# A change to a kernel

A Trainium2 kernel in raw Bass. Each change is traced through the code before it is run; then its result is given, and at the end why.

## The inputs

From the reference program:

~~~python
D_MODEL = 1024
BATCH = 1
SEQ = 512
DEPTH = 1
D_MIX = D_MODEL
D_RG = D_MIX // 2
D_SC = D_MIX - D_RG
RG_HEADS = 8
RG_HEAD_DIM = D_RG // RG_HEADS
RG_CONV = 4
RG_C = 8.0
SC_GROUPS = 8
SC_CONV = 3
D_IN_PROJ = 2 * D_RG + 3 * D_SC
N_GROUPS = 4
EXPERTS_PER_GROUP = 8
N_EXPERTS = N_GROUPS * EXPERTS_PER_GROUP
TOP_K = 2
D_EXPERT = D_MODEL // 4
LN_EPS = 1e-5
DEEPNORM_ALPHA = (2 * DEPTH) ** 0.25
DEEPNORM_BETA = (8 * DEPTH) ** -0.25
kernel_name = "hymba_rglru_shortconv_hmoe_deepnorm"
_drawn_inputs = setup_inputs
def setup_inputs(seed: int = 0) -> dict:
    key = jax.random.key(seed)
    ks = jax.random.split(key, 24)
    f32 = jnp.float32
    nrm = lambda k, shape, scale: jax.random.normal(k, shape, f32) * scale
    x = jax.random.normal(ks[0], (BATCH, SEQ, D_MODEL), f32)
    w_in = nrm(ks[1], (D_MODEL, D_IN_PROJ), D_MODEL ** -0.5)
    rg_conv_w = nrm(ks[2], (RG_CONV, D_RG), RG_CONV ** -0.5)
    rg_conv_b = nrm(ks[3], (D_RG,), 0.02)
    rg_gate_a_w = nrm(ks[4], (RG_HEADS, RG_HEAD_DIM, RG_HEAD_DIM), RG_HEAD_DIM ** -0.5)
    rg_gate_a_b = nrm(ks[5], (D_RG,), 0.02)
    rg_gate_x_w = nrm(ks[6], (RG_HEADS, RG_HEAD_DIM, RG_HEAD_DIM), RG_HEAD_DIM ** -0.5)
    rg_gate_x_b = nrm(ks[7], (D_RG,), 0.02)
    u = jax.random.uniform(ks[8], (D_RG,), f32, 0.9, 0.999)
    sq = u ** (1.0 / RG_C)
    rg_lambda = jnp.log(sq) - jnp.log1p(-sq)
    sc_conv_w = nrm(ks[9], (SC_CONV, D_SC), SC_CONV ** -0.5)
    w_out = nrm(ks[10], (D_MIX, D_MODEL), D_MIX ** -0.5) * DEEPNORM_BETA
    ln1_g = 1.0 + nrm(ks[11], (D_MODEL,), 0.02)
    ln1_b = nrm(ks[12], (D_MODEL,), 0.02)
    router_group_w = nrm(ks[13], (D_MODEL, N_GROUPS), D_MODEL ** -0.5)
    router_group_b = nrm(ks[14], (N_GROUPS,), 0.01)
    router_expert_w = nrm(ks[15], (D_MODEL, N_EXPERTS), D_MODEL ** -0.5)
    router_expert_b = nrm(ks[16], (N_EXPERTS,), 0.01)
    exp_w_gate = nrm(ks[17], (N_EXPERTS, D_MODEL, D_EXPERT), D_MODEL ** -0.5)
    exp_w_up = nrm(ks[18], (N_EXPERTS, D_MODEL, D_EXPERT), D_MODEL ** -0.5)
    exp_w_down = nrm(ks[19], (N_EXPERTS, D_EXPERT, D_MODEL), D_EXPERT ** -0.5) * DEEPNORM_BETA
    ln2_g = 1.0 + nrm(ks[20], (D_MODEL,), 0.02)
    ln2_b = nrm(ks[21], (D_MODEL,), 0.02)
    return {"x": x, "w_in": w_in, "rg_conv_w": rg_conv_w, "rg_conv_b": rg_conv_b,
            "rg_gate_a_w": rg_gate_a_w, "rg_gate_a_b": rg_gate_a_b,
            "rg_gate_x_w": rg_gate_x_w, "rg_gate_x_b": rg_gate_x_b,
            "rg_lambda": rg_lambda, "sc_conv_w": sc_conv_w, "w_out": w_out,
            "ln1_g": ln1_g, "ln1_b": ln1_b,
            "router_group_w": router_group_w, "router_group_b": router_group_b,
            "router_expert_w": router_expert_w, "router_expert_b": router_expert_b,
            "exp_w_gate": exp_w_gate, "exp_w_up": exp_w_up, "exp_w_down": exp_w_down,
            "ln2_g": ln2_g, "ln2_b": ln2_b}
def setup_inputs(seed=0):
    import zlib
    import numpy as np
    out = dict(_drawn_inputs(seed))
    spreads = {}
    factors = {'rg_gate_a_b': 36.758,
     'rg_gate_x_b': 35.302,
     'router_group_b': 18.269,
     'router_expert_b': 8.0,
     'ln2_g': 8.72,
     'ln2_b': 8.116}
    for name, (base, spread) in spreads.items():
        noise = np.random.default_rng([zlib.crc32(name.encode()), seed]).standard_normal(out[name].shape)
        drawn = base * np.exp(spread * noise) if base else spread * noise
        out[name] = __import__('jax').numpy.asarray(drawn.astype(out[name].dtype))
    for name, factor in factors.items():
        out[name] = (out[name] * factor).astype(out[name].dtype)
    return out
~~~

## The kernel

This version passes the check below. Parts that the changes do not touch are left out, as marked.

~~~python
from contextlib import ExitStack
import concourse.bass as bass
from concourse import mybir
F32 = mybir.dt.float32
F32R = mybir.dt.float32r
BF16 = mybir.dt.bfloat16
F16 = mybir.dt.float16
U32 = mybir.dt.uint32
I32 = mybir.dt.int32
ALU = mybir.AluOpType
ACT = mybir.ActivationFunctionType
AX = mybir.AxisListType.X
P = 128
BLOCK = 64
RING = 6
DN_FIRST = RING + 1
GU_FIRST = RING + 2
ROWS = 2
TOP_K = 2
RG_C = 8.0
LN_EPS = 1e-5
ALPHA = 2.0 ** 0.25
FAR = 1e30
RNE = 12582912.0
NO_ROW = 4096.0
WARM_UP_START = 14
WARM_UP_COUNTS = 37
WARM_UP_TURNED = 5
WARM_UP_FIRST = 8
WARM_UP_EXPERTS = 4
LOG_TERMS = 9
PIECES = 4
# ... lines 33 to 36 left out
):
    _, T, D = x.shape
    RG_TAPS, D_RG = rg_conv_w.shape
    SC_TAPS, D_SC = sc_conv_w.shape
    N_GROUPS = router_group_w.shape[1]
    N_EXP, _, F = exp_w_gate.shape
    PER_GROUP = N_EXP // N_GROUPS
    NR = N_GROUPS + N_EXP
    TT = T // P
    KT = D // P
    CT = D_RG // P
    H = D // 2
    CHUNK = 2048
    WCOLS = CHUNK // KT
    N_IN = 5 * D_RG // WCOLS
    N_OUT = D * D // P // CHUNK
    N_CHUNKS = N_IN + N_OUT
    HL = 3
    PER_BLOCK = D_RG // WCOLS
    MAX_OVER = TOP_K * T // BLOCK
    ITEMS = N_EXP + MAX_OVER
    assert T == 512 and D == 1024 and D_RG == D_SC == 512 and F == 256 and N_OUT == 4
    PARAMS = RG_TAPS + 4 + SC_TAPS
    P_RGW, P_RGB, P_AB, P_XB, P_LAM, P_SCW = 0, RG_TAPS, RG_TAPS + 1, RG_TAPS + 2, RG_TAPS + 3, RG_TAPS + 4
    with ExitStack() as ctx:
        base = -(-nc.sbuf_base // 64) * 64
        place = [base]
        def at(name, shape, dt, offset):
            return nc.alloc_sbuf_tensor_at(name, shape, dt, offset=offset)
        def sb(name, shape, dt=F32):
            n = 4 if dt != BF16 else 2
            for s in shape[1:]:
                n *= s
            t = at(name, shape, dt, place[0])
            place[0] += -(-n // 32) * 32
            return t
        ident = sb("ident", [P, P])
        tri = sb("tri", [P, P], BF16)
# ... lines 75 to 138 left out
        gelu_g = at("gelu_g", [P, CT, T], F32, shared)
        h1T = [at(f"h1T{b}", [P, KT, P], F32, shared + 4096 * b) for b in range(2)]
        shared_y = shared + 8192
        assert place[0] - shared_y >= 8192
        ring = place[0]
        SLOT = 24576
        wgu = [at(f"wgu{s}", [P, 2, KT, F], F32, ring + s * SLOT) for s in range(RING)]
        wdn = [at(f"wdn{s}", [P, 2, D], F32, ring + s * SLOT + 16384) for s in range(RING)]
        spare = ring + RING * SLOT
        wgu.append(at("wgu_spare", [P, 2, KT, F], F32, spare))
        wgu.append(wgu_first)
        wdn.append(wdn_first)
        assert spare + 16384 <= nc.sbuf_usable_end, (spare, nc.sbuf_usable_end)
        raw = [at(f"raw{b}", [P, CHUNK], F32, spare + 8192 * b) for b in range(2)]
        xT_hi = at("xT_hi", [P, KT, T], F32R, ring)
        xT_lo = at("xT_lo", [P, KT, T], F32R, ring + 16384)
        chan = ring + 32768
        PAD = RG_TAPS - 1
        rg_pad = [at(f"rg_pad{j}", [P, PAD + T], F32, chan + 2080 * j) for j in range(CT)]
        assert 2080 * CT <= 8320
        chan += 8320
        sc_c = [at(f"sc_c{j}", [P, T], F32, chan - 8320 + 2080 * j) for j in range(CT)]
        conv = [at(f"conv{j}", [P, T], F32, chan + 2080 * j) for j in range(CT)]
        sc_pad = [at(f"sc_pad{j}", [P, SC_TAPS - 1 + T], F32, chan + 2080 * j) for j in range(CT)]
        chan += 8320
# ... lines 164 to 170 left out
        chan += 3 * 2048
        assert chan <= ring + 3 * SLOT
        w_hi = [at(f"w_hi{b}", [P, CHUNK], F32R, ring + (3 + b) * SLOT) for b in range(HL)]
        w_lo = [at(f"w_lo{b}", [P, CHUNK], F32R, ring + (3 + b) * SLOT + 8192) for b in range(HL)]
        w_hi = [w_hi[c % HL] for c in range(N_CHUNKS - 1)] + [at("w_hi_last", [P, CHUNK], F32R, spare + 8192 * (N_CHUNKS % 2))]
        w_lo = [w_lo[c % HL] for c in range(N_CHUNKS - 1)] + [at("w_lo_last", [P, CHUNK], F32R, spare + 8192 * (1 - N_CHUNKS % 2))]
        Y3 = 3
        y_first = at("y_first", [P, Y3, SLOT // 4], F32R, ring + 3 * SLOT)
        y_rest = at("y_rest", [P, 2 * KT * P], F32R, shared_y)
        y_base = ring + 5 * SLOT + 16384
        def y_cols(lo, k, skip):
            c = skip + (lo * KT + k) * P
            return slice(c, c + P)
        def y_tiles(lo, k):
            return y_first[:, :, y_cols(lo, k, 4096)], y_rest[:, y_cols(lo, k, 0)]
        def y_tile(lo, k, t):
            return y_first[:, t, y_cols(lo, k, 4096)] if t < Y3 else y_rest[:, y_cols(lo, k, 0)]
        def by_tiles(src):
            return src[:, 0:Y3 * P].rearrange("p (t n) -> p t n", t=Y3), src[:, Y3 * P:]
        par_rows = at("par_rows", [PARAMS, D_RG], F32, shared)
        iota_i = at("iota_i", [P, 120], I32, y_base + 4096)
# ... lines 192 to 200 left out
        NP = TOP_K * TT
# ... lines 202 to 215 left out
        over_cmp = at("over_cmp", [1, MAX_OVER, N_EXP], F16, route + 3072)
        assert wr_place + NP * BLOCK * 2 <= wr_place + KT * NR * 4
        DVE_ADDED = 1
        def z_of(t, h):
            return pair_y[t][1][:, h * H:(h + 1) * H] if t < DVE_ADDED else psum[2 * t + h][:, :]
        h1_rows = nc.dram_tensor("h1_rows", (2 * T, H), F32, kind="Internal").ap()
        y_pairs = nc.dram_tensor("y_pairs", (2 * TOP_K * T, H), F32, kind="Internal").ap()
        psum = [ctx.enter_context(nc.psum_tensor(f"bank{b}", [P, 512], F32)) for b in range(8)]
        def sem(name):
            return ctx.enter_context(nc.semaphore(name))
        params_in = sem("params_in")
        gates_in = sem("gates_in")
        x_in = [sem(f"x_in{q}") for q in range(PIECES)]
        raw_in = [sem(f"raw_in{b}") for b in range(2)]
        raw_first = [sem(f"raw_first{q}") for q in range(PIECES)]
        ln1_in = sem("ln1_in")
        ln2_in = sem("ln2_in")
        router_in = sem("router_in")
        gu_in = [sem(f"gu_in{s}") for s in range(GU_FIRST)]
        dn_in = [sem(f"dn_in{s}") for s in range(DN_FIRST)]
        over_gu_in = sem("over_gu_in")
        over_dn_in = sem("over_dn_in")
        ident_done = sem("ident_done")
        const_pool = sem("const_pool")
        const_done = sem("const_done")
        pads_zero = sem("pads_zero")
        par_turned = sem("par_turned")
        par_ready = sem("par_ready")
        x_turned = sem("x_turned")
        xT_hi_ready = sem("xT_hi_ready")
        xT_lo_ready = sem("xT_lo_ready")
        w_hi_first = sem("w_hi_first")
# ... lines 248 to 298 left out
        xTg_ready = sem("xTg_ready")
        gu_summed = sem("gu_summed")
        gated_ready = sem("gated_ready")
        hid_ready = sem("hid_ready")
        hid_turned = sem("hid_turned")
        hidT_ready = sem("hidT_ready")
        dn_summed = sem("dn_summed")
        y_copied = sem("y_copied")
        pool_chain = sem("pool_chain")
# ... lines 308 to 322 left out
        BLOCK_ORDER = (0, 1, 3, 4, 2)
        def w_in_chunk(c):
            col = BLOCK_ORDER[c // PER_BLOCK] * D_RG + c % PER_BLOCK * WCOLS
            return w_in[:, col:col + WCOLS].rearrange("(k p) n -> p k n", p=P)
        def w_out_chunk(c):
            h, kh = divmod(c - N_IN, 2)
            return w_out[kh * 512:(kh + 1) * 512, h * 512:(h + 1) * 512].rearrange("(k p) n -> p k n", p=P)
        def chunks_used(eng, n):
            if n <= N_IN:
                eng.wait_ge(projected, 2 * n)
            elif n == N_IN + 1:
                eng.wait_ge(out_half, 1)
            else:
                eng.wait_ge(mixed, TT)
        def static(i):
            return isinstance(i, int)
        def gu_of(w, e):
            w = w[e:e + 1] if static(e) else w[bass.ds(e, 1)]
            return w.rearrange("a (h p j) f -> p (a h) (j f)", h=2, p=P)
        def dn_of(e):
            w = exp_w_down[e:e + 1] if static(e) else exp_w_down[bass.ds(e, 1)]
            return w.rearrange("a (p j) d -> p (a j d)", p=P)
        def gu_place(s, which):
            return wgu[s][:, which, :, :].rearrange("p (h j) f -> p h (j f)", h=2)
        def gu_slot(q):
            return q if q < GU_FIRST else (q - 2) % RING
        def dn_slot(q):
            return q if q < DN_FIRST else (q - 1) % RING
        def gu_loads(q, r):
            return r + (1 if q < GU_FIRST else (q - 2) // RING + 1)
        def dn_loads(q, r):
            return r + (1 if q < DN_FIRST else (q - 1) // RING + 1)
        def rounds(engine, body):
            head, turns = GU_FIRST, (N_EXP - 1 - GU_FIRST) // RING
            for q in range(head):
                body(q, 0)
            with engine.Fori(0, turns) as r:
                for u in range(RING):
                    body(head + u, r)
            for q in range(head + turns * RING, N_EXP):
                body(q, 0)
        def overflow(engine, body):
            n = engine.value_load(n_over[0:1, 0:1], min_val=0, max_val=MAX_OVER)
            with engine.If(n > 0):
                with engine.Fori(0, n) as j:
                    body(j)
        def before(q, r):
            n = RING // ROWS
            return r * (16 * n) + 16 * (q // ROWS) if not static(r) else 16 * (r * n + q // ROWS)
        def mains(b):
            return 16 * len(range(b, N_EXP, ROWS))
        def gathered(q, r):
            return before(q, r) + (0 if q % ROWS == 0 else 16)
        def wait_free(eng, done, i, lag):
            if not static(i) or i >= lag:
                eng.wait_ge(done, i + 1 - lag)
        block = ctx.enter_context(nc.Block())
        @block.sync
        def _(sp_):
            def load_x(q):
                cols = slice(q * D // PIECES, (q + 1) * D // PIECES)
                sp_.dma_start(xres[:, :, cols], x_rows_dram[:, cols].rearrange("(t p) d -> p t d", p=P)).then_inc(x_in[q], 16)
            def load_first(q):
                ks = slice(q * KT // PIECES, (q + 1) * KT // PIECES)
                sp_.dma_start(raw[0][:, :].rearrange("p (k n) -> p k n", k=KT)[:, ks, :], w_in_chunk(0)[:, ks, :]).then_inc(raw_first[q], 16)
# ... lines 388 to 390 left out
            for c in range(1, N_CHUNKS):
                if c >= 2:
                    sp_.wait_ge(w_hi_ready, c - 1)
                    sp_.wait_ge(w_lo_ready, c - 1)
                k = KT if c < N_IN else KT // 2
                sp_.dma_start(raw[c % 2][:, :].rearrange("p (k n) -> p k n", k=k),
                              w_in_chunk(c) if c < N_IN else w_out_chunk(c)).then_inc(raw_in[c % 2], 16)
            def load_gu(e, s, done):
                sp_.dma_start(gu_place(s, 0), gu_of(exp_w_gate, e)).then_inc(done, 16)
                sp_.dma_start(gu_place(s, 1), gu_of(exp_w_up, e)).then_inc(done, 16)
            def load_dn(e, s, done):
                sp_.dma_start(wdn[s][:, :, :].rearrange("p j d -> p (j d)"), dn_of(e)).then_inc(done, 16)
            chunks_used(sp_, N_IN)
            load_gu(0, 0, gu_in[0])
            load_dn(0, 0, dn_in[0])
            sp_.wait_ge(y_lo_ready, KT)
            for s in range(1, 3):
                load_gu(s, s, gu_in[s])
                load_dn(s, s, dn_in[s])
            first, second = (3 + c % HL for c in (N_IN, N_IN + 1))
            last, = {3, 4, 5} - {first, second}
            chunks_used(sp_, N_IN + 1)
            load_gu(first, first, gu_in[first])
            chunks_used(sp_, N_IN + 2)
            load_gu(second, second, gu_in[second])
            for t in range(Y3):
                sp_.wait_ge(mixed, TT + t + 1)
                load_dn(3 + t, 3 + t, dn_in[3 + t])
            sp_.wait_ge(mixed, 2 * TT)
            load_gu(last, last, gu_in[last])
            load_gu(RING, RING, gu_in[RING])
            sp_.wait_ge(h1_ready, 2 * TT)
            load_dn(RING, RING, dn_in[RING])
            sp_.wait_ge(h1_stored, 16 * TT)
            sp_.wait_ge(first_summed, 2)
            load_gu(RING + 1, RING + 1, gu_in[RING + 1])
            def refill_gu(q, r):
                used = q - GU_FIRST if static(r) and q < GU_FIRST + RING else q - RING
                sp_.wait_ge(gu_summed, used + 1 + r * RING)
                load_gu(q + r * RING, gu_slot(q), gu_in[gu_slot(q)])
            def refill_dn(q, r):
                used = q - DN_FIRST if static(r) and q < DN_FIRST + RING else q - RING
                sp_.wait_ge(dn_summed, used + 1 + r * RING)
                load_dn(q + r * RING, dn_slot(q), dn_in[dn_slot(q)])
            LEAD = 2
            head = GU_FIRST + RING - LEAD + 1
            turns = (N_EXP - LEAD - head) // RING
            refill_gu(GU_FIRST, 0)
            for q in range(DN_FIRST, head):
                refill_gu(q + LEAD, 0)
                refill_dn(q, 0)
            with sp_.Fori(0, turns) as r:
                for u in range(RING):
                    refill_gu(head + u + LEAD, r)
                    refill_dn(head + u, r)
            q = head + turns * RING
            refill_gu(q + LEAD, 0)
            refill_dn(q, 0)
            for q in range(q + 1, N_EXP):
                refill_dn(q, 0)
                if q + LEAD < N_EXP:
                    refill_gu(q + LEAD, 0)
            last_of_1 = max(q for q in range(N_EXP) if gu_slot(q) == 1)
            sp_.wait_ge(gu_summed, last_of_1 + 1)
            sp_.dma_start(h1[:, :, :].rearrange("p t (a h) -> p t a h", a=2),
                          h1_rows.rearrange("(t p a) h -> p t a h", p=P, a=2)).then_inc(h1_in, 16)
            def load_over(j):
                e = sp_.value_load(over_exp_i[0:1, bass.ds(j, 1)], min_val=0, max_val=N_EXP - 1)
                sp_.wait_ge(dn_summed, j + N_EXP)
                load_gu(e, 0, gu_in[0])
                load_dn(e, 0, dn_in[0])
            overflow(sp_, load_over)
            sp_.wait_ge(y_scattered[(N_EXP - 4) % ROWS], 16 * ((N_EXP - 4) // ROWS + 1))
            sp_.dma_start(ln2g[:, :], row(ln2_g).to_broadcast([P, D])).then_inc(ln2_in, 16)
            sp_.dma_start(ln2b[:, :], row(ln2_b).to_broadcast([P, D])).then_inc(ln2_in, 16)
# ... lines 466 to 483 left out
        def _(pool):
# ... lines 485 to 534 left out
            def gather(b, rows):
                pool.indirect_dma_start(out=xg[b][:, :], out_offset=None, in_=h1_rows,
                                        in_offset=bass.IndirectOffsetOnAxis(ap=rows, axis=0),
                                        bounds_check=2 * T - 1, oob_is_err=False).then_inc(x_gathered[b], 16)
            def scatter(b, rows):
                pool.indirect_dma_start(out=y_pairs, out_offset=bass.IndirectOffsetOnAxis(ap=rows, axis=0),
                                        in_=ys[b][:, :], in_offset=None,
                                        bounds_check=2 * TOP_K * T - 1, oob_is_err=False).then_inc(y_scattered[b], 16)
            for i in range(1, ROWS):
                gather(i, x_rows[:, i:i + 1])
            SCATTER_LAG = 2
# ... lines 546 to 581 left out
        def _(act):
# ... lines 583 to 585 left out
            def first_cols(t, q):
                return t[:, q * CHUNK // PIECES:(q + 1) * CHUNK // PIECES]
            def split_hi_first(q):
                act.wait_ge(raw_first[q], 16)
                act.activation(first_cols(w_hi[0], q), first_cols(raw[0], q), ACT.Copy).then_inc(w_hi_first if q < PIECES - 1 else w_hi_ready, 1)
            def split_hi(c):
                act.wait_ge(raw_in[c % 2], 16 * (c // 2 + c % 2))
                if c == N_CHUNKS - 1:
                    act.wait_ge(w_lo_ready, c)
                elif c >= HL:
                    chunks_used(act, c - HL + 1)
                act.activation(w_hi[c][:, :], raw[c % 2][:, :], ACT.Copy).then_inc(w_hi_ready, 1)
# ... lines 598 to 602 left out
            def evacuate(c, func, dst):
                for n in range(2):
                    act.wait_ge(projected, 2 * c + n + 1)
                    act.activation(dst[2 * (c % 2) + n], psum[(2 * c + n) % 4][:, :], func).then_inc(act_evacuated, 1)
            def y_split_hi(k, src):
                act.wait_ge(y_ready, k + 1)
                dst, parts = y_tiles(0, k), by_tiles(src)
                act.activation(dst[0], parts[0], ACT.Copy)
                act.activation(dst[1], parts[1], ACT.Copy).then_inc(y_hi_ready, 1)
# ... lines 612 to 653 left out
            def copy_h1T(t):
                for n in range(2):
                    act.wait_ge(h1_turned, 2 * t + n + 1)
                    if t >= 2:
                        act.wait_ge(logits_summed, t - 1)
                    act.activation(h1T[t % 2][:, 4 * n:4 * n + 4, :], psum[4 + 2 * (t % 2) + n][:, :], ACT.Copy).then_inc(h1T_ready, 1)
# ... lines 660 to 668 left out
            def gate(i, b, lag):
                act.wait_ge(gu_summed, i + 1)
                wait_free(act, hid_ready, i, lag)
                act.activation(gated[b][:, :], psum[2 + b][0:BLOCK, 0:F], ACT.Silu).then_inc(gated_ready, 1)
            def copy_y(i, b, yb, scattered):
                act.wait_ge(dn_summed, i + 1)
                if not static(scattered) or scattered > 0:
                    act.wait_ge(y_scattered[yb], scattered)
                act.activation(ys[yb][:, :], psum[6 + b][:, :], ACT.Copy).then_inc(y_copied, 1)
            def copy_main_y(q, r):
                copy_y(q + r * RING, q % 2, q % ROWS, before(q, r))
            def act_item(q, r):
                gate(q + r * RING, q % 2, 2)
                if q >= 1:
                    copy_main_y(q - 1, r)
            rounds(act, act_item)
            copy_main_y(N_EXP - 1, 0)
            def act_over(j):
                gate(j + N_EXP, 0, 1)
                copy_y(j + N_EXP, 0, 0, 16 * j + mains(0))
# ... lines 689 to 702 left out
        def _(pe):
            def keep_busy(bank, n):
                for _ in range(n):
                    pe.transpose(bank[:, 0:P], ident[:, :], ident[:, :])
            pe.wait_ge(ident_done, 2)
            keep_busy(psum[7], WARM_UP_START)
            def turn_x_columns(q):
                pe.wait_ge(x_in[q], 16)
                for k in range(q * KT // PIECES, (q + 1) * KT // PIECES):
                    for t in range(TT):
                        mm = pe.transpose(psum[k][:, t * P:(t + 1) * P], xres[:, t, k * P:(k + 1) * P], ident[:, :])
                    mm.then_inc(x_turned, 1)
            turn_x_columns(0)
            def products(dst, a_hi, a_lo, b_hi, b_lo, start, stop):
                pe.matmul(dst, a_hi, b_hi, start=start, stop=False)
                pe.matmul(dst, a_hi, b_lo, start=False, stop=False)
                return pe.matmul(dst, a_lo, b_hi, start=False, stop=stop)
# ... lines 720 to 775 left out
            def out_products(c, t, first, last):
                hi, lo = (w[c][:, :].rearrange("p (k n) -> p k n", k=4) for w in (w_hi, w_lo))
                kh = (c - N_IN) % 2
                bank = psum[(4 if c - N_IN < 2 else 0) + t]
                for k in range(4):
                    mm = products(bank[:, :], y_tile(0, 4 * kh + k, t), y_tile(1, 4 * kh + k, t), hi[:, k, :], lo[:, k, :],
                                  first and k == 0, last and k == 3)
                return mm
# ... lines 784 to 798 left out
            def turn_h1(t, halves=(0, 1)):
                if t >= 2:
                    pe.wait_ge(h1T_ready, 2 * (t - 1))
                for n in halves:
                    pe.wait_ge(h1_ready, 2 * t + n + 1)
                    for k in range(4):
                        mm = pe.transpose(psum[4 + 2 * (t % 2) + n][:, k * P:(k + 1) * P], xres[:, t, (4 * n + k) * P:(4 * n + k + 1) * P], ident[:, :])
                    mm.then_inc(h1_turned, 1)
            def router(t):
                if t == 0:
                    pe.wait_ge(router_in, 16 * 4)
                for k in range(KT):
                    if k % 4 == 0:
                        pe.wait_ge(h1T_ready, 2 * t + k // 4 + 1)
                    for q in range(2):
                        toks = slice(64 * q, 64 * q + 64)
                        mm = pe.matmul(psum[t][toks, 0:NR], h1T[t % 2][:, k, toks], wr[:, k, :], start=k == 0, stop=k == KT - 1)
                mm.then_inc(logits_summed, 1)
            for t in range(TT):
                out_products(N_IN + 2, t, True, False)
                out_products(N_IN + 3, t, False, True).then_inc(mixed, 1)
                if t >= 2:
                    turn_h1(t - 2)
# ... lines 822 to 831 left out
            for t in range(TT + 1):
                dst = psum[0][:, t * N_EXP:(t + 1) * N_EXP]
                for q in range(min(t, TT)):
                    mm = pe.matmul(dst, ones[:, :], chosen_b[:, q, :], start=q == 0, stop=t == TT and q == TT - 1)
                if t < TT:
                    mm = pe.matmul(dst, tri[:, :], chosen_b[:, t, :], start=t == 0, stop=True)
            mm.then_inc(counted, 1)
            keep_busy(psum[7], WARM_UP_FIRST)
            def sum_rows(bank, col, slots, hots):
                for n in range(NP):
                    for half in range(2):
                        mm = pe.matmul(psum[bank][half * BLOCK:(half + 1) * BLOCK, col:col + hots.shape[2]], slots[:, n, :], hots[:, n, :],
                                       start=n == 0, stop=n == NP - 1)
                return mm
            def take_first(n):
                cols = slice(n * F, (n + 1) * F)
                for t in range(TT):
                    for h in range(2):
                        mm = pe.matmul(psum[4 + n][h * BLOCK:(h + 1) * BLOCK, 0:F], hot_first[:, t, :],
                                       xres[:, t, h * H:(h + 1) * H][:, cols], start=t == 0, stop=t == TT - 1)
                mm.then_inc(first_summed, 1)
# ... lines 853 to 859 left out
            def turn_x(i, b, g, lag, filled, count):
                pe.wait_ge(filled, count)
                wait_free(pe, xTg_ready, i, lag)
                for j in range(4):
                    rows = xg[g][:, :].rearrange("p (m j) -> p j m", j=4)[:, j, :]
                    mm = pe.transpose(psum[b][:, j * P:(j + 1) * P], rows, ident[:, :])
                mm.then_inc(xg_turned, 1)
            def gate_up(i, s, b, lag, loads):
                pe.wait_ge(gu_in[s], 32 * loads)
                pe.wait_ge(xTg_ready, i + 1)
                wait_free(pe, hid_ready, i, lag)
                for k in range(KT):
                    h, j = divmod(k, 4)
                    for which in range(2):
                        mm = pe.matmul(psum[2 + b][BLOCK * which:BLOCK * which + BLOCK, 0:F],
                                       xTg[b][:, j, h * BLOCK:(h + 1) * BLOCK], wgu[s][:, which, k, :],
                                       start=k == 0, stop=k == KT - 1)
                mm.then_inc(gu_summed, 1)
            def turn_hid(i, b, lag):
                pe.wait_ge(hid_ready, i + 1)
                wait_free(pe, hidT_ready, i, lag)
                for j in range(2):
                    cols = hid[b][:, :].rearrange("p (m j) -> p j m", j=2)[:, j, :]
                    mm = pe.transpose(psum[4 + b][:, j * P:(j + 1) * P], cols, ident[:, :])
                mm.then_inc(hid_turned, 1)
            def down(i, s, b, lag, loads):
                pe.wait_ge(dn_in[s], 16 * loads)
                pe.wait_ge(hidT_ready, i + 1)
                wait_free(pe, y_copied, i, lag)
                for j in range(2):
                    for n in range(2):
                        mm = pe.matmul(psum[6 + b][BLOCK * n:BLOCK * n + BLOCK, :], hidT[b][:, j, :],
                                       wdn[s][:, j, n * H:(n + 1) * H], start=j == 0, stop=j == 1)
                mm.then_inc(dn_summed, 1)
            def turn_main_x(q, r):
                turn_x(q + r * RING, q % 2, q % ROWS, 2, x_gathered[q % ROWS], gathered(q, r))
            def main_down(q, r):
                down(q + r * RING, dn_slot(q), q % 2, 2, dn_loads(q, r))
            def pe_item(q, r):
                if q > 1 and (not static(r) or q + 1 < N_EXP):
                    turn_main_x(q + 1, r)
                gate_up(q + r * RING, gu_slot(q), q % 2, 2, gu_loads(q, r))
                if q == 0:
                    turn_main_x(1, 0)
                    return
                if q == 1:
                    turn_hid(0, 0, 2)
                    turn_main_x(2, 0)
                if q == 2:
                    pe.wait_ge(over_hot_ready, 2)
                    sum_rows(3, 0, over_slot, over_x_hot)
                    sum_rows(3, MAX_OVER, over_slot, over_y_hot).then_inc(over_summed, 1)
                if q >= 1:
                    main_down(q - 1, r)
                turn_hid(q + r * RING, q % 2, 2)
            keep_busy(psum[7], WARM_UP_EXPERTS)
            turn_x(0, 0, 0, 2, first_copied, 2)
            keep_busy(psum[7], WARM_UP_TURNED)
            rounds(pe, pe_item)
            main_down(N_EXP - 1, 0)
            def pe_over(j):
                i = j + N_EXP
                loads = [j + 1 + sum(of(q) == 0 for q in range(N_EXP)) for of in (gu_slot, dn_slot)]
                turn_x(i, 0, 0, 1, x_gathered[0], 16 * j + mains(0))
                gate_up(i, 0, 0, 1, loads[0])
                turn_hid(i, 0, 1)
                down(i, 0, 0, 1, loads[1])
            overflow(pe, pe_over)
            n = pe.value_load(n_over[0:1, 0:1], min_val=0, max_val=MAX_OVER)
            pe.wait_ge(y_copied, n + N_EXP)
            pe.wait_ge(h1_in, 16)
            pe.wait_ge(diag_ready, 1)
            for t in range(TT):
                for h in range(2):
                    pe.matmul(psum[2 * t + h][:, :], diag[:, 0, :], h1[:, t, h * H:(h + 1) * H], start=True, stop=False)
            pe.wait_ge(diag_ready, 1 + TOP_K * TT)
            for t in range(TT):
                last = 0 if t < DVE_ADDED else TOP_K - 1
                for k in range(last + 1):
                    pe.wait_ge(pairs_in[t][k], 16)
                    for h in range(2):
                        mm = pe.matmul(psum[2 * t + h][:, :], diag[:, 1 + TOP_K * t + k, :], pair_y[t][k][:, h * H:(h + 1) * H],
                                       start=False, stop=k == last)
                        if k == last:
                            mm.then_inc(z_summed, 1)
        @block.vector
        def _(dve_):
            v = dve_
            chain = [0]
            def link(ins):
                chain[0] += 1
                ins.then_inc(dve, 1)
                v.wait_ge(dve, chain[0])
            def split_lo(c):
                v.wait_ge(w_hi_ready, c + 1)
                v.tensor_tensor(w_lo[c][:, :], raw[c % 2][:, :], w_hi[c][:, :], ALU.subtract).then_inc(w_lo_ready, 1)
            def step(ins):
                chain[0] += 1
                ins.then_inc(dve, 1)
            def before_last():
                v.wait_ge(dve, chain[0] - 1)
            def split_lo_first(q):
                cols = slice(q * CHUNK // PIECES, (q + 1) * CHUNK // PIECES)
                if q < PIECES - 1:
                    v.wait_ge(w_hi_first, q + 1)
                else:
                    v.wait_ge(w_hi_ready, 1)
                v.tensor_tensor(w_lo[0][:, cols], raw[0][:, cols], w_hi[0][:, cols], ALU.subtract).then_inc(w_lo_first if q < PIECES - 1 else w_lo_ready, 1)
            for k in range(KT):
                if k % (KT // PIECES) == 0:
# ... lines 970 to 987 left out
            link(v.scalar_tensor_tensor(out=ser, in0=ser, scalar=1.0, in1=q, op0=ALU.add, op1=ALU.mult))
            link(v.tensor_scalar(tmp, lam, -1.0, 0.0, ALU.mult, ALU.max))
            link(v.scalar_tensor_tensor(out=tmp, in0=ser, scalar=2.0, in1=tmp, op0=ALU.mult, op1=ALU.add))
            link(v.tensor_scalar(nc8[:, :], tmp, RG_C, None, ALU.mult))
            v.tensor_scalar(c8[:, :], tmp, -RG_C, None, ALU.mult).then_inc(c8_ready, 1)
            def taps(dst, src, j, first, n, bias, done=None):
                w = lambda i: par[:, j, first + i:first + i + 1]
                if bias is None:
                    link(v.tensor_scalar(dst, src(n - 1), w(n - 1), None, ALU.mult))
                else:
                    link(v.tensor_scalar(dst, src(n - 1), w(n - 1), bias, ALU.mult, ALU.add))
                for i in range(n - 1):
                    ins = v.scalar_tensor_tensor(out=dst, in0=src(i), scalar=w(i), in1=dst, op0=ALU.mult, op1=ALU.add)
                    if i == n - 2 and done is not None:
                        ins.then_inc(done, 1)
                    else:
                        link(ins)
            def rg_conv(j):
                v.wait_ge(act_evacuated, j + 1)
                v.wait_ge(pads_zero, j + 1)
                taps(conv[j][:, 0:T], lambda i: rg_pad[j][:, i:i + T], j, P_RGW, RG_TAPS, par[:, j, P_RGB:P_RGB + 1], xc_ready)
            def drive(j):
                a, u, m = gr[j][:, :], gi[j][:, :], conv[j][:, 0:T]
                v.wait_ge(decay_in, j + 1)
                link(v.tensor_tensor(u, u, m, ALU.mult))
                link(v.tensor_tensor(m, a, a, ALU.mult))
                v.scalar_tensor_tensor(out=m, in0=m, scalar=1.0, in1=th[j], op0=ALU.add, op1=ALU.mult).then_inc(drive_sq, 1)
            def recurrence(j):
                a, u, m = gr[j][:, :], gi[j][:, :], conv[j][:, 0:T]
                v.wait_ge(drive_root, j + 1)
                link(v.tensor_tensor(u, u, m, ALU.mult))
                link(v.tensor_tensor_scan(m, a, u, 0.0, ALU.mult, ALU.add))
                v.tensor_tensor(th[j], m, gelu_g[:, j, :], ALU.mult).then_inc(y_ready, 1)
            def short_products(j):
                v.wait_ge(projected, 12 + j + 1)
                v.wait_ge(act_evacuated, 8 + j + 1)
                v.tensor_tensor(sc_pad[j][:, SC_TAPS - 1:SC_TAPS - 1 + T], psum[j % 4][:, :], sc_c[j][:, :], ALU.mult).then_inc(dve_evacuated, 1)
            def short_taps(j):
                v.wait_ge(pads_zero, CT + j + 1)
                v.wait_ge(dve_evacuated, j + 1)
                taps(sc_conv[j][:, :], lambda i: sc_pad[j][:, i:i + T], j, P_SCW, SC_TAPS, None)
            def y_short(j):
                v.wait_ge(projected, 16 + j + 1)
                v.tensor_tensor(y_sc[j][:, :], psum[j % 4][:, :], sc_conv[j][:, :], ALU.mult).then_inc(y_ready, 1)
            def y_split_lo(k, src):
                v.wait_ge(y_hi_ready, k + 1)
                hi, dst, parts = y_tiles(0, k), y_tiles(1, k), by_tiles(src)
                v.tensor_tensor(dst[0], parts[0], hi[0], ALU.subtract)
                v.tensor_tensor(dst[1], parts[1], hi[1], ALU.subtract).then_inc(y_lo_ready, 1)
# ... lines 1037 to 1067 left out
            def residual(n):
                h, t = divmod(n, TT)
                part = xres[:, t, h * H:(h + 1) * H]
                v.wait_ge(mixed, n + 1)
                link(v.scalar_tensor_tensor(out=part, in0=part, scalar=ALPHA, in1=psum[(4, 0)[h] + t][:, :], op0=ALU.mult, op1=ALU.add))
                link(v.bn_stats(stats[:, t, h, :], part))
            def take_moments(t, var_done):
                link(v.bn_aggr(moments[:, t, :], stats[:, t, :, :]))
                v.tensor_scalar(rstd[:, t:t + 1], moments[:, t, 1:2], LN_EPS, None, ALU.add).then_inc(var_done, 1)
            def take_logits(t):
                v.wait_ge(logits_summed, t + 1)
                v.tensor_tensor(logits[:, t, :], psum[t][:, 0:NR], rbias[:, :], ALU.add).then_inc(routed, 1)
# ... lines 1080 to 1102 left out
            HALVES = [slice(0, TT // 2), slice(TT // 2, TT)]
            by_group = lambda ap: ap.rearrange("p t (g n) -> p t g n", g=N_GROUPS)
            def in_halves(instruction):
                for ts in HALVES:
                    before_last()
                    step(instruction(ts))
            def first_max(values, top, key, key_top, hot, key_down, n):
                in_halves(lambda ts: v.tensor_reduce(top[:, ts], values[:, ts, :], AX, ALU.max))
                in_halves(lambda ts: v.tensor_tensor(key[:, ts, :], values[:, ts, :], over_n(top[:, ts], n), ALU.is_equal))
                in_halves(lambda ts: v.tensor_tensor(key[:, ts, :], key[:, ts, :], down_of(key_down, n), ALU.mult))
                in_halves(lambda ts: v.tensor_reduce(key_top[:, ts], key[:, ts, :], AX, ALU.max))
                in_halves(lambda ts: v.tensor_tensor(hot[:, ts, :], key[:, ts, :], over_n(key_top[:, ts], n), ALU.is_equal))
# ... lines 1115 to 1140 left out
            def copy_xT(i, b, lag):
                v.wait_ge(xg_turned, i + 1)
                wait_free(v, gu_summed, i, lag)
                v.tensor_copy(xTg[b][:, :, :], psum[b][:, :].rearrange("p (j m) -> p j m", j=4)).then_inc(xTg_ready, 1)
            down_half = (BLOCK - 1) / (2.0 * BLOCK)
# ... lines 1146 to 1171 left out
            def match_over():
                link(v.tensor_tensor(over_match[:, :, :], up_slot[:, 1:1 + MAX_OVER].unsqueeze(1).to_broadcast([P, NP, MAX_OVER]),
                                     per_pair(item[:, :], MAX_OVER), ALU.is_equal))
                v.tensor_tensor(over_slot[:, :, :], up_slot.unsqueeze(1).to_broadcast([P, NP, BLOCK]), per_pair(slot[:, :], BLOCK), ALU.is_equal)
                v.tensor_tensor(over_x_hot[:, :, :], over_match[:, :, :], per_pair(x_place, MAX_OVER), ALU.mult).then_inc(over_hot_ready, 1)
                v.tensor_tensor(over_y_hot[:, :, :], over_match[:, :, :], per_pair(y_place, MAX_OVER), ALU.mult).then_inc(over_hot_ready, 1)
            def find_over():
                link(v.tensor_copy(n_over[:, :], extra_sum[0:1, N_EXP - 1:N_EXP]))
                link(v.tensor_tensor(over_cmp[:, :, :], extra_sum[0:1, :].unsqueeze(1).to_broadcast([1, MAX_OVER, N_EXP]),
                                     up_slot[0:1, 0:MAX_OVER].unsqueeze(2).to_broadcast([1, MAX_OVER, N_EXP]), ALU.is_le))
                link(v.tensor_reduce(over_exp[:, :], over_cmp[:, :, :], AX, ALU.add))
                link(v.tensor_copy(over_exp_i[:, :], over_exp[:, :]))
            def take_over():
                v.wait_ge(over_summed, 1)
                v.tensor_scalar(x_rows[:, N_EXP:ITEMS], psum[3][:, 0:MAX_OVER], half_no_row, None, ALU.add).then_inc(rows_ready, 1)
                v.tensor_scalar(y_rows[:, N_EXP:ITEMS], psum[3][:, MAX_OVER:2 * MAX_OVER], half_no_row, None, ALU.add).then_inc(rows_ready, 1)
            def take_weights():
                v.wait_ge(gexp_ready, 2)
                link(v.tensor_reduce(gsum[:, :], gexp[:, :, :], AX, ALU.add))
                link(v.tensor_scalar(wsum[:, :], vexp[:, :], 1.0, None, ALU.add))
                link(v.tensor_tensor(wsum[:, :], wsum[:, :], gsum[:, :], ALU.mult))
                link(v.reciprocal(weight[:, 0, :], wsum[:, :]))
                v.tensor_tensor(weight[:, 1, :], weight[:, 0, :], vexp[:, :], ALU.mult).then_inc(weights_ready, 1)
            def make_hid(i, b, lag):
                v.wait_ge(gated_ready, i + 1)
                wait_free(v, hid_turned, i, lag)
                v.tensor_tensor(hid[b][0:BLOCK, :], gated[b][:, :], psum[2 + b][BLOCK:2 * BLOCK, 0:F], ALU.mult).then_inc(hid_ready, 1)
            def copy_hidT(i, b, lag):
                v.wait_ge(hid_turned, i + 1)
                wait_free(v, dn_summed, i, lag)
                v.tensor_copy(hidT[b][:, :, :], psum[4 + b][:, 0:2 * P].rearrange("p (j m) -> p j m", j=2)[:, :, 0:BLOCK]).then_inc(hidT_ready, 1)
            def dve_item(q, r):
                i = q + r * RING
                if not static(r) or q + 1 < N_EXP:
                    copy_xT(i + 1, (q + 1) % 2, 2)
                if q == 0:
# ... lines 1208 to 1217 left out
            def dve_over(j):
                i = j + N_EXP
                copy_xT(i, 0, 1)
                make_hid(i, 0, 1)
                copy_hidT(i, 0, 1)
            overflow(v, dve_over)
            v.wait_ge(ln2_in, 32)
            for t in range(TT):
# ... lines 1226 to 1237 left out
                v.tensor_scalar(rstd[:, t:t + 1], moments[:, t, 1:2], LN_EPS, None, ALU.add).then_inc(var2_ready, 1)
                halves = (0, 1) if t == TT - 1 else (1,)
                for h in halves:
                    cols = slice(h * H, (h + 1) * H)
# ... lines 1242 to 1248 left out
                for h in halves:
                    z = pair_y[t][1][:, h * H:(h + 1) * H]
                    v.scalar_tensor_tensor(out=z, in0=z, scalar=rstd[:, t:t + 1], in1=ln2b[:, h * H:(h + 1) * H],
                                           op0=ALU.mult, op1=ALU.add).then_inc(out_ready, 1)
_INS = ["x", "w_in", "rg_conv_w", "rg_conv_b", "rg_gate_a_w", "rg_gate_a_b", "rg_gate_x_w", "rg_gate_x_b",
        "rg_lambda", "sc_conv_w", "w_out", "ln1_g", "ln1_b", "router_group_w", "router_group_b",
        "router_expert_w", "router_expert_b", "exp_w_gate", "exp_w_up", "exp_w_down", "ln2_g", "ln2_b"]
def kernel(**inputs):
    import numpy as _np
    import concourse.bacc as _bacc
    from concourse import mybir as _mybir
    from concourse.bass_utils import run_bass_kernel_spmd as _run
    nc = _bacc.Bacc("TRN2", target_bir_lowering=False, num_devices=1)
    arrays, args = {}, []
    for name in _INS:
        a = _np.ascontiguousarray(inputs[name])
        arrays[f"in_{name}"] = a
        args.append(nc.dram_tensor(f"in_{name}", a.shape, _mybir.dt.from_np(a.dtype), kind="ExternalInput").ap())
    shape = tuple(inputs["x"].shape)
    args.append(nc.dram_tensor("out_0", shape, _mybir.dt.float32, kind="ExternalOutput").ap())
    hybrid_moe_layer(nc, *args)
    r = _run(nc, [arrays], core_ids=[0])
    return r.results[0]["out_0"]
~~~

## The check

Each version is built for the chip and then run in the instruction-level simulator with its race detector on. The run must end, and the outputs must be finite and agree with the reference within bounds. A version can fail by a data race, a semaphore race, a deadlock, NaN or inf, wrong values, a read of memory that it has not written, or a refusal by the build. The simulator fills memory that was never written with NaN and refuses most reads of bytes that still belong to an earlier tile.

## Change 1, to the kernel above

~~~diff
--- before.py
+++ after.py
@@ -13,8 +13,7 @@
 P = 128
 BLOCK = 64
 RING = 6
-DN_FIRST = RING + 1
-GU_FIRST = RING + 2
+FIRST = RING + 2
 ROWS = 2
 TOP_K = 2
 RG_C = 8.0
@@ -148,7 +147,8 @@
         wgu.append(at("wgu_spare", [P, 2, KT, F], F32, spare))
         wgu.append(wgu_first)
         wdn.append(wdn_first)
-        assert spare + 16384 <= nc.sbuf_usable_end, (spare, nc.sbuf_usable_end)
+        wdn.append(at("wdn_extra", [P, 2, D], F32, spare + 16384))
+        assert spare + 24576 <= nc.sbuf_usable_end, (spare, nc.sbuf_usable_end)
         raw = [at(f"raw{b}", [P, CHUNK], F32, spare + 8192 * b) for b in range(2)]
         xT_hi = at("xT_hi", [P, KT, T], F32R, ring)
         xT_lo = at("xT_lo", [P, KT, T], F32R, ring + 16384)
@@ -231,8 +231,8 @@
         ln1_in = sem("ln1_in")
         ln2_in = sem("ln2_in")
         router_in = sem("router_in")
-        gu_in = [sem(f"gu_in{s}") for s in range(GU_FIRST)]
-        dn_in = [sem(f"dn_in{s}") for s in range(DN_FIRST)]
+        gu_in = [sem(f"gu_in{s}") for s in range(FIRST)]
+        dn_in = [sem(f"dn_in{s}") for s in range(FIRST)]
         over_gu_in = sem("over_gu_in")
         over_dn_in = sem("over_dn_in")
         ident_done = sem("ident_done")
@@ -344,16 +344,12 @@
             return w.rearrange("a (p j) d -> p (a j d)", p=P)
         def gu_place(s, which):
             return wgu[s][:, which, :, :].rearrange("p (h j) f -> p h (j f)", h=2)
-        def gu_slot(q):
-            return q if q < GU_FIRST else (q - 2) % RING
-        def dn_slot(q):
-            return q if q < DN_FIRST else (q - 1) % RING
-        def gu_loads(q, r):
-            return r + (1 if q < GU_FIRST else (q - 2) // RING + 1)
-        def dn_loads(q, r):
-            return r + (1 if q < DN_FIRST else (q - 1) // RING + 1)
+        def slot_of(q):
+            return q if q < FIRST else (q - 2) % RING
+        def loads_of(q, r):
+            return r + (1 if q < FIRST else (q - 2) // RING + 1)
         def rounds(engine, body):
-            head, turns = GU_FIRST, (N_EXP - 1 - GU_FIRST) // RING
+            head, turns = FIRST, (N_EXP - 1 - FIRST) // RING
             for q in range(head):
                 body(q, 0)
             with engine.Fori(0, turns) as r:
@@ -403,6 +399,7 @@
             chunks_used(sp_, N_IN)
             load_gu(0, 0, gu_in[0])
             load_dn(0, 0, dn_in[0])
+            load_dn(RING + 1, RING + 1, dn_in[RING + 1])
             sp_.wait_ge(y_lo_ready, KT)
             for s in range(1, 3):
                 load_gu(s, s, gu_in[s])
@@ -424,33 +421,29 @@
             sp_.wait_ge(h1_stored, 16 * TT)
             sp_.wait_ge(first_summed, 2)
             load_gu(RING + 1, RING + 1, gu_in[RING + 1])
+            def used_by(q, r):
+                return q + r * RING - (FIRST if static(r) and q < FIRST + RING else RING)
             def refill_gu(q, r):
-                used = q - GU_FIRST if static(r) and q < GU_FIRST + RING else q - RING
-                sp_.wait_ge(gu_summed, used + 1 + r * RING)
-                load_gu(q + r * RING, gu_slot(q), gu_in[gu_slot(q)])
+                sp_.wait_ge(gu_summed, used_by(q, r) + 1)
+                load_gu(q + r * RING, slot_of(q), gu_in[slot_of(q)])
             def refill_dn(q, r):
-                used = q - DN_FIRST if static(r) and q < DN_FIRST + RING else q - RING
-                sp_.wait_ge(dn_summed, used + 1 + r * RING)
-                load_dn(q + r * RING, dn_slot(q), dn_in[dn_slot(q)])
-            LEAD = 2
-            head = GU_FIRST + RING - LEAD + 1
-            turns = (N_EXP - LEAD - head) // RING
-            refill_gu(GU_FIRST, 0)
-            for q in range(DN_FIRST, head):
-                refill_gu(q + LEAD, 0)
+                sp_.wait_ge(dn_summed, used_by(q, r) + 1)
+                load_dn(q + r * RING, slot_of(q), dn_in[slot_of(q)])
+            head = FIRST + RING
+            turns = (N_EXP - 1 - head) // RING
+            refill_gu(FIRST, 0)
+            for q in range(FIRST, head):
+                refill_gu(q + 1, 0)
                 refill_dn(q, 0)
             with sp_.Fori(0, turns) as r:
                 for u in range(RING):
-                    refill_gu(head + u + LEAD, r)
+                    refill_gu(head + u + 1, r)
                     refill_dn(head + u, r)
-            q = head + turns * RING
-            refill_gu(q + LEAD, 0)
-            refill_dn(q, 0)
-            for q in range(q + 1, N_EXP):
+            for q in range(head + turns * RING, N_EXP):
+                if q + 1 < N_EXP:
+                    refill_gu(q + 1, 0)
                 refill_dn(q, 0)
-                if q + LEAD < N_EXP:
-                    refill_gu(q + LEAD, 0)
-            last_of_1 = max(q for q in range(N_EXP) if gu_slot(q) == 1)
+            last_of_1 = max(q for q in range(N_EXP) if slot_of(q) == 1)
             sp_.wait_ge(gu_summed, last_of_1 + 1)
             sp_.dma_start(h1[:, :, :].rearrange("p t (a h) -> p t a h", a=2),
                           h1_rows.rearrange("(t p a) h -> p t a h", p=P, a=2)).then_inc(h1_in, 16)
@@ -894,11 +887,11 @@
             def turn_main_x(q, r):
                 turn_x(q + r * RING, q % 2, q % ROWS, 2, x_gathered[q % ROWS], gathered(q, r))
             def main_down(q, r):
-                down(q + r * RING, dn_slot(q), q % 2, 2, dn_loads(q, r))
+                down(q + r * RING, slot_of(q), q % 2, 2, loads_of(q, r))
             def pe_item(q, r):
                 if q > 1 and (not static(r) or q + 1 < N_EXP):
                     turn_main_x(q + 1, r)
-                gate_up(q + r * RING, gu_slot(q), q % 2, 2, gu_loads(q, r))
+                gate_up(q + r * RING, slot_of(q), q % 2, 2, loads_of(q, r))
                 if q == 0:
                     turn_main_x(1, 0)
                     return
@@ -919,11 +912,11 @@
             main_down(N_EXP - 1, 0)
             def pe_over(j):
                 i = j + N_EXP
-                loads = [j + 1 + sum(of(q) == 0 for q in range(N_EXP)) for of in (gu_slot, dn_slot)]
+                loads = j + 1 + sum(slot_of(q) == 0 for q in range(N_EXP))
                 turn_x(i, 0, 0, 1, x_gathered[0], 16 * j + mains(0))
-                gate_up(i, 0, 0, 1, loads[0])
+                gate_up(i, 0, 0, 1, loads)
                 turn_hid(i, 0, 1)
-                down(i, 0, 0, 1, loads[1])
+                down(i, 0, 0, 1, loads)
             overflow(pe, pe_over)
             n = pe.value_load(n_over[0:1, 0:1], min_val=0, max_val=MAX_OVER)
             pe.wait_ge(y_copied, n + N_EXP)
@@ -1258,7 +1251,7 @@
     import concourse.bacc as _bacc
     from concourse import mybir as _mybir
     from concourse.bass_utils import run_bass_kernel_spmd as _run
-    nc = _bacc.Bacc("TRN2", target_bir_lowering=False, num_devices=1)
+    nc = _bacc.Bacc("TRN2", target_bir_lowering=False, num_devices=1, dynamic_dma_scratch_size=4096)
     arrays, args = {}, []
     for name in _INS:
         a = _np.ascontiguousarray(inputs[name])
~~~

### Trace

1. Hunks, in the diff's order.
   - `DN_FIRST`=7 and `GU_FIRST`=8 merge into `FIRST`=8.
   - `wdn` gains index 7, `wdn_extra`, at `spare + 16384`; the space assert grows by 8192 bytes.
   - `dn_in` gains an eighth semaphore.
   - `gu_slot`/`dn_slot` become `slot_of`, `gu_loads`/`dn_loads` become `loads_of`; `rounds` uses `FIRST`.
   - SP issues `load_dn(7, 7, dn_in[7])` early.
   - The refill functions share `used_by`; `LEAD` goes, and the gate/up load runs one expert ahead of the down load instead of two.
   - `last_of_1`, `main_down`, `gate_up` and `pe_over` use the new functions.
   - `Bacc` gets `dynamic_dma_scratch_size=4096`.

2. List indices. `wdn` starts with RING=6 entries (0..5); `wdn.append(wdn_first)` is 6 and `wdn_extra` is 7. `wgu` has 0..5, `wgu_spare` as 6 and `wgu_first` as 7. Eight places each match `FIRST`=8, and `dn_in` has indices 0..7. The shape `[P, 2, D]` F32 is 8192 bytes, the size of the other `wdn` entries.

3. Space. `wdn_extra` covers `spare+16384` to `spare+24576`. The old assert guaranteed `spare+16384 <= end`, with unseen slack. The need grows by 8192. The Trainium skill's SBUF page gives a 16 KiB carveout per partition for the SWDGE descriptor rings. If the 4096 replaces that, 12288 bytes return, net 4096 to the good, whether the carveout lies below `nc.sbuf_base` or above `sbuf_usable_end`, since every offset derives from `base`. The absolute total cannot be formed because allocations are left out; the relative sum holds on that reading of the argument.

4. Does the smaller scratch starve Pool's descriptors? The visible Pool DMAs are the indirect `gather` and `scatter`: up to 128 rows of 512 floats, 2048 bytes per row. A 16-byte descriptor per row is 2048 bytes of descriptors per side, and the rings spread over 16 partitions per side, so each ring partition would hold 256 descriptors in 4096 bytes. Even a few transfers in flight fit. The skill's hang page warns of a hang when descriptors overflow the carveout. Other Pool DMAs lie in left-out lines, so a small residual risk stays.

5. Does the early load of expert 7 overwrite anything live? `raw[0]`, `raw[1]`, `w_hi_last` and `w_lo_last` sit at `spare` and `spare+8192`, each 8192 bytes, ending at `spare+16384`. `wgu_spare` [P,2,8,256] F32 is 16384 bytes and ends at the same place. `iota_i` lies at `y_base+4096`, below `spare`. The old assert bounded the layout there. No printed buffer reaches into the extra 8 KiB, so no earlier reader exists, and the only later reader is the down product.

6. Who reads it and after which wait? `main_down(7, 0)` gives slot 7 and `loads_of(7,0)`=1, so PE waits `dn_in[7] >= 16`, the full count of the single load. Slot 7 is never refilled: `slot_of(q)` for q≥8 is 0..5. The same holds for slot 6.

7. First refills, by hand. `refill_gu(8, 0)`: `used_by`=0, waits `gu_summed >= 1`, slot 0. Then for q=8: `refill_gu(9)` waits `gu_summed >= 2`, slot 1; `refill_dn(8)` waits `dn_summed >= 1`, slot 0, previously expert 0. For q=13: `refill_gu(14)` is outside `q < FIRST + RING`=14, so `used_by`=8, wait 9, slot 0, whose last user is indeed expert 8. `refill_dn(13)` waits `dn_summed >= 6`, slot 5, previously expert 5. All owners match.

8. Loop and tail. `head`=14, `turns`=(32-1-14)//6=2. At r=0, u=0: `refill_gu(15)` waits 10, slot 1, last used by 9; `refill_dn(14)` waits 9, slot 0, last used by 8. At r=1, u=5: `refill_gu(20, 1)` loads expert 26 into slot 0 and waits 21, expert 20 done; `refill_dn(19, 1)` loads 25 into slot 5 and waits 20, expert 19 done. The tail q=26..31 loads gate/up 27..31 and down 26..31. At q=26 `static(0)` holds but 26<14 does not, so RING is subtracted. Every expert is loaded exactly once.
   - The register expression `q + r * RING - 6 + 1` uses the same kind of subtraction as `i + 1 - lag` in `wait_free`, already applied to loop values.

9. Load counts at PE. `rounds` runs heads 0..7, three turns of 8..13, then 26..31. `loads_of(8, r)`=r+2 for slot 0: experts 8, 14, 20 give 2, 3, 4. Expert 26: 24//6+1=5. Slot 0 is loaded for 0, 8, 14, 20, 26: five times, so `pe_over` waits j+6 loads, matching `load_over`'s extra loads for both semaphores. Gate/up counts are 32 per load, down 16. Could two loads on one semaphore mix? Each refill follows the product that already waited for the prior full count, so no.

10. Can SP's in-order waits deadlock? PE's item order is turn x(q+1), gate_up(q), main_down(q-1), turn_hid(q). In the steady state `refill_gu(q+1)` needs gate_up(q-5), which comes after main_down(q-7); downs through q-1 have been issued. `refill_dn(q)` needs down(q-6), which follows gate_up(q-5); that gate/up weight is already issued. At the transition, `refill_gu(14)` needs gate_up(8), after down(6), whose weights are initial. The shorter lead removes only slack. No cycle closes.

11. The initial order: the added DMA has no wait of its own beyond `chunks_used(sp_, N_IN)`, already met. `load_gu(7)` keeps its `h1_stored` and `first_summed` waits. `load_dn(6)` is unchanged.

12. Does the new down mapping disturb late buffers laid over the slots? The last down users move: old slots 0..5 ended with 31, 26, 27, 28, 29, 30; new ones with 26, 27, 28, 29, 30, 31. `h1` is loaded after gate/up of expert 27, the last of slot 1, and is guarded by `gu_summed` alone, so the wait is about a gate/up area, whose mapping has not changed; the wait is equal to before.

13. `ln2g`/`ln2b` are loaded after `y_scattered[0] >= 16*15`, meaning item 28. Their addresses are in left-out lines. In `wgu[2]` or `wdn[2]` they are safe, as both end with 28 now. In `wdn[3]` the old last user was 28 and the new one is 29, which would become unordered. The printed lines do not decide between these. `load_over` uses slot 0 after `dn_summed >= j+32`, so it is safe. The pair loads are also unseen.

14. Weighing. The ring arithmetic, ownership waits, counts and progress all close, and no operand form is new. The riskiest new access is the early write of `wdn_extra`; its bytes lie above every printed buffer, and `dn_in[7]` orders its read. The remaining risks are the unseen place of `ln2g`, which could give a race on the moved down slots, and the reduced descriptor scratch. Neither is established, so the forecast is a pass.

Verdict before the run: it passes the check (chance of passing: 80 in 100).

### Result

The version deadlocked.

~~~text
DeadlockException: Deadlock detected!
simulate(): machine quiescent with 5 timeline(s) still parked — deadlock:
  The program has branches, so an instruction said to be still to come may never run.
  Core 0: PE is stuck at I-2746 (EventSemaphore, just before kernel.py:884): dn_in7 (Sem130) is 16 and must be >= 32. Everything found on this core that adds to it has run; SP I-260 (DMACopy, kernel.py:398) is the last in program order.
  Core 0: PL is stuck at I-708 (RegisterMove, just before kernel.py:533): y_copied (Sem203) is 13 and must be >= 14. ACT I-1175 (Activation, kernel.py:670) adds 1 on each pass of its loop, and ACT is stuck in that loop at I-4109; 13 more instructions would add to it.
  Core 0: SP is stuck at I-412 (DMACopy, kernel.py:398): dn_summed (Sem202) is 13 and must be >= 14. PE I-2753 (Matmult, kernel.py:884) adds 1 on each pass of its loop, and PE is stuck in that loop at I-2746; 13 more instructions would add to it.
  Core 0: ACT is stuck at I-4109 (FusedRegOps, just before kernel.py:670): dn_summed (Sem202) is 13 and must be >= 14. PE I-2753 (Matmult, kernel.py:884) adds 1 on each pass of its loop, and PE is stuck in that loop at I-2746; 13 more instructions would add to it.
  Core 0: DVE is stuck at I-3867 (EventSemaphore, just before kernel.py:1195): hid_turned (Sem200) is 14 and must be >= 15. PE I-2757 (Matmult, kernel.py:876) adds 1 on each pass of its loop, and PE is stuck in that loop at I-2746; 12 more instructions would add to it.
~~~

## Trying a fix

PE waits for `dn_in7` to reach 32, but slot 7 is loaded once, giving 16. In `rounds` the loop starts at `head`=8, and `pe_item(8, r)` calls `main_down(7, r)`, one item behind. `slot_of(7)` is 7 and `loads_of(7, r)` is r+1: right for expert 7 at r=0, wrong at r=1, where the item is expert 13, held in slot 5. `dn_summed`=13 means that experts 0 to 12 are done; the other four engines wait behind PE. Before, `DN_FIRST`=7 put item 7 in the ring already; merging it into `FIRST`=8 set off the fault. The loop must start where item q-1 is periodic too, at 9. Changing `head` cures this at its source; a special case in `main_down` would need shifted registers. SP's loop starts at 14 and has no such slip.

~~~diff
--- before.py
+++ after.py
@@ -350,5 +350,6 @@
             return r + (1 if q < FIRST else (q - 2) // RING + 1)
         def rounds(engine, body):
-            head, turns = FIRST, (N_EXP - 1 - FIRST) // RING
+            head = FIRST + 1
+            turns = (N_EXP - 1 - head) // RING
             for q in range(head):
                 body(q, 0)
~~~

With `head`=9, `turns` is 22//6=3: the loop covers 9 to 26 and the tail 27 to 31. Its first `main_down(8, r)` gives slot 0 and counts r+2, right for experts 8, 14 and 20; `main_down(26, 0)` waits five loads. Parities survive because `RING` is even. Left-out bodies passed to `rounds` likely follow the same period. The remaining risk is step 13's: `ln2g` or pair loads over moved down slots, hidden until now. A pass is likelier. Chance of passing: 73 in 100.

The patched version passed the check.

The run confirms that with `head` at 9 the kernel ends, with outputs in bounds and no race reported; the patched version was not run on a chip. The patch cures the fault and keeps the whole change. It gives up no loop form: in each engine that uses `rounds`, q=8 is now unrolled and q=26 moves into the loop, which still has three turns of six items. Peeling q=8 in PE alone would also do (not run). A special case in `main_down` would need a choice of slot at run time, not shifted registers as the try says: `loads_of(7, r)`, which is r+1, is already the count of slot 5 for experts 13 and 19, but slot 7 is right only at r=0. That the left-out bodies follow the same period was a guess.

## Why change 1 failed

The deciding rule comes from the code: a Python branch on `q`, such as the one in `slot_of`, is decided once while the loop body is built and stays fixed for all turns. So each index that such a function takes in a register loop, the lagged `q - 1` included, must already lie in that function's periodic part. Before the change `DN_FIRST`, one less than `GU_FIRST`, ensured this. A chip would hang too, since no further instruction raises the semaphore (not run).

The trace in hindsight. Step 6 went wrong. It checked `main_down(7, 0)` and "the single load", as if item 7's down product ran at r=0 only. Step 9 listed "three turns of 8..13" but applied those indices only to each item's own expert and never to the lagged call `main_down(q - 1, r)`. Putting r=1 into `loads_of(7, r)`, beside step 6's one load, would have shown the fault.

Step 10's "No cycle closes" did not rule out a deadlock: a wait that no remaining load can meet needs no cycle. Step 9's claim that each refill follows a product that waited for the prior full count is also false: the down product of expert 13 waits on `dn_in[7]`, never on `dn_in[5]`. Step 14's claim that counts and progress all close falls too.

The recounts of SP's refills in steps 7 and 8 hold. The possible `ln2g` overlap of step 13 is untouched by the repair, and the patched version passed.

To carry over. When a change moves the start-up length of a ring used inside a register loop, evaluate each lagged call such as `main_down(q - 1, r)` at the loop's first index for r=1. Compare its slot and load count with those the loader gives the same expert.
